# A change to a kernel

A Trainium2 kernel in Tile. Each change is traced through the code before it is run; then its result is given, and at the end why.

## The inputs

From the reference program:

~~~python
D_MODEL = 1024
BATCH = 1
SEQ = 1024
DEPTH = 1
HEAD_DIM = 64
NSA_HEADS = 8
NSA_KV_HEADS = 2
SWA_HEADS = 8
SWA_KV_HEADS = 2
CMP_BLOCK = 32
CMP_STRIDE = 16
CMP_HIDDEN = 256
SLC_BLOCK = 64
N_SELECT = 16
NSA_WINDOW = 512
SWA_WINDOW = 128
Q_BLOCK = 128
RMS_EPS = 1e-6
NEG = -1e30
BIG = 1e30
NSA_WIDTH = NSA_HEADS * HEAD_DIM
SWA_WIDTH = SWA_HEADS * HEAD_DIM
KV_NSA = NSA_KV_HEADS * HEAD_DIM
KV_SWA = SWA_KV_HEADS * HEAD_DIM
SPLIT_SIZES = (NSA_WIDTH, 2 * KV_NSA, 2 * KV_NSA, 2 * KV_NSA, 3 * NSA_HEADS, NSA_WIDTH,
               SWA_WIDTH, 2 * KV_SWA, SWA_WIDTH, 2 * D_MODEL)
D_IN = sum(SPLIT_SIZES)
kernel_name = 'hybrid_nsa_swa_sink_gated_block'
_drawn_inputs = setup_inputs
def setup_inputs(seed: int = 0) -> dict:
    key = jax.random.key(seed)
    ks = jax.random.split(key, 20)
    D, L, dh = D_MODEL, DEPTH, HEAD_DIM
    nrm = lambda k, shape, fan: jax.random.normal(k, shape, jnp.float32) * (fan ** -0.5)
    return {
        'x': jax.random.normal(ks[0], (BATCH, SEQ, D), jnp.float32),
        'c': jax.random.normal(ks[1], (BATCH, D), jnp.float32),
        'w_ada': nrm(ks[2], (L, D, 3 * D), D) * 0.5,
        'b_ada': 0.01 * jax.random.normal(ks[3], (L, 3 * D), jnp.float32),
        'g_pre': 1.0 + 0.05 * jax.random.normal(ks[4], (L, D), jnp.float32),
        'g_post': 1.0 + 0.05 * jax.random.normal(ks[5], (L, D), jnp.float32),
        'w_in': nrm(ks[6], (L, D, D_IN), D),
        'pe_cmp_k': 0.02 * jax.random.normal(ks[7], (L, CMP_BLOCK, dh), jnp.float32),
        'pe_cmp_v': 0.02 * jax.random.normal(ks[8], (L, CMP_BLOCK, dh), jnp.float32),
        'w_cmp_k1': nrm(ks[9], (L, CMP_BLOCK * dh, CMP_HIDDEN), CMP_BLOCK * dh),
        'w_cmp_k2': nrm(ks[10], (L, CMP_HIDDEN, dh), CMP_HIDDEN),
        'w_cmp_v1': nrm(ks[11], (L, CMP_BLOCK * dh, CMP_HIDDEN), CMP_BLOCK * dh),
        'w_cmp_v2': nrm(ks[12], (L, CMP_HIDDEN, dh), CMP_HIDDEN),
        'w_o_nsa': nrm(ks[13], (L, NSA_WIDTH, D), NSA_WIDTH),
        'w_o_swa': nrm(ks[14], (L, SWA_WIDTH, D), SWA_WIDTH),
        'w_out': nrm(ks[15], (L, D, D), D),
        'sinks': jax.random.normal(ks[16], (L, SWA_HEADS), jnp.float32),
    }
def setup_inputs(seed=0):
    import zlib
    import numpy as np
    out = dict(_drawn_inputs(seed))
    spreads = {}
    factors = {'b_ada': 4.259, 'pe_cmp_k': 64.0, 'pe_cmp_v': 8.0}
    for name, (base, spread) in spreads.items():
        noise = np.random.default_rng([zlib.crc32(name.encode()), seed]).standard_normal(out[name].shape)
        drawn = base * np.exp(spread * noise) if base else spread * noise
        out[name] = __import__('jax').numpy.asarray(drawn.astype(out[name].dtype))
    for name, factor in factors.items():
        out[name] = (out[name] * factor).astype(out[name].dtype)
    return out
~~~

## The kernel

This version passes the check below. Parts that the changes do not touch are left out, as marked.

~~~python
from contextlib import ExitStack
import concourse.bass as bass
import concourse.tile as tile
from concourse import mybir
from concourse.masks import make_identity
F32 = mybir.dt.float32
F32R = mybir.dt.float32r
AF = mybir.ActivationFunctionType
ALU = mybir.AluOpType
PSUM = bass.MemoryType.PSUM
DRAM = bass.MemoryType.DRAM
P = 128
D = 1024
S = 1024
HS = 512
KC = D // P
NT = S // P
EPS = 1e-6
LATE = (0.5, 0.5)
LAG = 4
WARM = (7, 6, 3, 1, 1)
WBUFS = 6
AHEAD = 3
PRIO = 1500
BIGF = 3.0e38
OFF_QA, OFF_KC, OFF_VC, OFF_KS, OFF_VS, OFF_KW, OFF_VW = 0, 512, 640, 768, 896, 1024, 1152
OFF_GN, OFF_ZA, OFF_QB, OFF_KB, OFF_VB, OFF_ZB, OFF_MG = 1280, 1304, 1816, 2328, 2456, 2584, 3096
def w_blocks():
    names, cols = [], []
    def add(name, pieces):
        names.append(name)
        cols.append(pieces)
    add("KB", [(OFF_KB, 128)])
    add("KCR", [(OFF_KC, 128)])
    add("VCR", [(OFF_VC, 128)])
    for g in range(2):
        for p in range(2):
            add(f"QB{g}{p}", [(OFF_QB + (2 * g + p) * 128, 128)])
    for g in range(2):
        for p in range(2):
            add(f"QA{g}{p}", [(OFF_QA + (2 * g + p) * 128, 128)])
        add(f"KA{g}", [(OFF_KS + 64 * g, 64), (OFF_KW + 64 * g, 64)])
    for k in range(4):
        add(f"ZA{k}", [(OFF_ZA + k * 128, 128)])
    for k in range(4):
        add(f"ZB{k}", [(OFF_ZB + k * 128, 128)])
    for m in range(8):
        add(f"MA{m}", [(OFF_MG + m * 128, 128)])
        add(f"MB{m}", [(OFF_MG + 1024 + m * 128, 128)])
    return names, cols
W_NAMES, W_COLS = w_blocks()
PAIRS = [("ZA0", "ZA1"), ("ZA2", "ZA3")] + [(f"MA{2 * m}", f"MA{2 * m + 1}") for m in range(4)] + [(f"MB{m + 4}", f"MB{m}") for m in range(4)]
NP = len(PAIRS)
# ... lines 54 to 59 stand in the diff
def hybrid_kernel(tc, io, out):
    nc = tc.nc
    es = ExitStack()
    main = es.enter_context(tc.tile_pool(name="main", bufs=1))
    wp = es.enter_context(tc.tile_pool(name="wp", bufs=2))
    sm = es.enter_context(tc.tile_pool(name="sm", bufs=1, side="right"))
    dram = es.enter_context(tc.tile_pool(name="dram", bufs=1, space=DRAM))
    ps = es.enter_context(tc.tile_pool(name="ps", bufs=1, space=PSUM))
    BANKS = {"s": 3, "pt": 2, "pv": 1, "pj": 2}
    def bank(tag):
        return ps.tile([P, 512], F32, tag=tag, name=f"b_{tag}", bufs=BANKS[tag])
    last = {}
    def chain(tag, ins):
        if tag in last and last[tag].ins.engine == ins.ins.engine:
            tc.add_manual_dep(
                ins.ins, last[tag].ins.name,
                mybir.DependencyInfo(mybir.DependencyClass.NoSync, mybir.DependencyReason.DATA), reason=tag)
        last[tag] = ins
    marks = []
    hold = [None]
    ended = []
    done = [0.0]
    owed = []
    def mark(ins, columns):
        for o in [o for o in owed if o[0] <= done[0]]:
            after(ins, o[1])
            owed.remove(o)
        marks.append((done[0], ins))
        done[0] += columns / 2400
    def held(at):
        return next((ins for d, ins in reversed(marks) if d <= at), marks[0][1])
    def after(ins, other):
        tc.add_manual_dep(
            ins.ins, other.ins.name,
            mybir.DependencyInfo(mybir.DependencyClass.NoSync, mybir.DependencyReason.DATA), reason="pace")
    cyc = [0]
    def anybank():
        order = ["s", "pt", "pj", "s", "pv", "pt", "s", "pj"]
        cyc[0] += 1
        return bank(order[cyc[0] % 8])
    main.tile([P, 96], F32, name="pad")
    ident = main.tile([P, P], F32, name="ident")
    make_identity(nc, ident)
    ones = main.tile([P, P], F32, name="ones")
    nc.vector.memset(ones, 1.0)
    neg1 = sm.tile([P, 1], F32, name="neg1")
    nc.vector.memset(neg1, -0.5)
    smalls = sm.tile([P, 64], F32, name="smalls")
    nc.scalar.dma_start(smalls, io["smalls"])
    g_pre, b_sh, b_sc, b_gt = (smalls[:, 8 * k : 8 * k + 8] for k in range(4))
    g_post = smalls[:, 32:40]
    nsink = sm.tile([P, 8], F32, name="nsink")
    nc.vector.tensor_scalar(nsink, smalls[:, 40:48], -1.0, None, ALU.mult)
    cvalid = smalls[:, 48:49]
    mod = sm.tile([P, 24], F32, name="mod")
    amod = sm.tile([P, 8], F32, name="amod")
    gates = sm.tile([P, NT, 3, 2, 4], F32, name="gates")
    hh = [[main.tile([P, HS], F32R, name=f"hh{k}", tag=f"hh{k}_{n}") for n in range(2)] for k in range(KC)]
    hl = [[main.tile([P, HS], F32R, name=f"hl{k}", tag=f"hl{k}_{n}") for n in range(2)] for k in range(KC)]
    o_dram = [dram.tile([P, S], F32, name=f"od{k}", tag=f"od{k}") for k in range(8)]
    KH = KC // 2
    s_dram = [{n: dram.tile([P, KH, P], F32, name=f"s{n}{p}", tag=f"s{n}{p}") for n in ("S1", "S2", "S3", "S4")}
              for p in range(NP)]
    x_dram, u_dram, e_dram = ([dram.tile([P, HS], F32, name=f"{n}d{p}", tag=f"{n}d{p}") for p in range(NP)]
# ... lines 124 to 129 left out
    def raw_half(src, shape=(P, KH, P)):
        raw = wp.tile(shape, F32, name="wraw", tag="wraw", bufs=3)
        chain("wraw", nc.sync.dma_start(raw, src))
        return raw, shape
    cast_count = [0]
    def split_half(raw, shape, low=None):
        wh = wp.tile(shape, F32R, name="wh", tag="wh", bufs=WBUFS)
        wl = wp.tile(shape, F32R, name="wl", tag="wl", bufs=WBUFS)
        if low is None and hold[0] is None and not ended:
            cast_count[0] += 1
            if cast_count[0] < 3:
                after(ins := nc.vector.tensor_copy(wh, raw), last["dve"])
                last["cast"] = ins
            else:
                after(ins := nc.scalar.copy(wh, raw), last["act"])
# ... lines 145 to 147 left out
        if low is None:
# ... lines 149 to 153 left out
    def load_half(src, shape=(P, KH, P), low=None):
        return split_half(*raw_half(src, shape), low=low)
    def load_block_raw(name):
        src = io["w_blk"][W_IDX[name]]
        return [raw_half(src[:, KH * j : KH * j + KH, :]) for j in range(2)]
    def load_block(name, low=None):
        return [split_half(*raw, low=low) for raw in load_block_raw(name)]
    def proj_half(w, half, get, between=None):
        t = get()
        for kc in range(KC):
            mid = between() if between and kc == 2 else None
            if mid:
                after(mid, ins)
            wh, wl = (x[:, kc % KH, :] for x in w[kc // KH])
            ins = nc.tensor.matmul(t, lhsT=wh, rhs=hh[kc][half], start=(kc == 0), stop=False)
            if mid:
                after(ins, mid)
            if kc == 0:
                chain("pj", ins)
                if hold[0] is not None:
                    after(ins, hold[0])
# ... lines 175 to 181 left out
    def v_products(half, k, i, t, w):
        sl = slice(i * P, i * P + P)
# ... lines 184 to 194 left out
    def in_turn(products, between=(), at=2):
        for n in range(3):
            if n == at:
# ... lines 198 to 217 left out
    def form_gates(half):
        ge = gates[:, 4 * half : 4 * half + 4].rearrange("p i b g r -> p (i b g r)")
        after(nc.scalar.activation(ge, ge, AF.Exp, scale=-1.0), last["act"])
# ... lines 221 to 231 left out
    with tc.tile_pool(name="pro", bufs=1, reuse_waits="tile") as pro:
        def load(tile, src):
            chain("ld", nc.sync.dma_start(tile, src))
# ... lines 235 to 254 left out
        def keep_warm(n):
            for _ in range(n):
# ... lines 257 to 259 left out
        def adapt_high(half, k, src, t):
            sc, sh = (amod if half == 0 else mod[:, 8:])[:, k : k + 1], mod[:, k : k + 1]
            act(nc.scalar.activation(hh[k][half], src, AF.Identity, bias=sh, scale=sc))
            act(nc.scalar.activation(t, src, AF.Identity, bias=sh, scale=sc))
# ... lines 264 to 275 left out
        was = [new_wa() for _ in range(4)]
        rows = [pro.tile([P, D], F32, name="xr", tag="xr", bufs=4) for _ in range(4)]
        raws = [pro.tile([P, 408 + 384], F32, name="wfr", tag="wfr", bufs=2) for _ in range(2)]
# ... lines 279 to 286 left out
        def load_ada(blk):
# ... lines 288 to 290 left out
            for n in range(parts):
                ns = slice(n * D // parts, (n + 1) * D // parts)
# ... lines 293 to 305 left out
        with tc.high_priority():
# ... lines 307 to 341 left out
            for n in range(2):
                ns = slice(n * HS, n * HS + HS)
# ... lines 344 to 375 left out
        src = io["w_blk"][W_IDX["VCR"]]
        raw_v, xn = [], []
        for j in range(2):
            raw_v.append(raw_half(src[:, KH * j : KH * j + KH, :]))
# ... lines 380 to 408 left out
        sp = bank("s")
        tk = proj_half(wk, 0, lambda: bank("pv"))
        tv = proj_half(wv, 0, lambda: bank("pt"), lambda: nc.tensor.matmul(sp, lhsT=ones, rhs=dg, start=True, stop=True))
        rstd = pro.tile([P, HS], F32, name="rstd", tag="rstd", bufs=1)
        act(nc.scalar.copy(rstd, sp))
# ... lines 414 to 425 left out
            adapt_low(1, k, xs1[k])
    kq = attn_es.enter_context(tc.tile_pool(name="kq", bufs=1, reuse_waits="tile"))
    vc2 = kq.tile([P, 2, 2, 2, 64], F32R, name="vc2")
    Q = {}
    K = {}
    def q_block(mixer, g, p, half, w, t=None, act=lambda i: i, dve=lambda i: i):
        if t is None:
            t = proj_half(w, half, lambda: bank("pj"))
        for r in range(2):
            h = 4 * g + 2 * p + r
            qs = -(2.0 ** (h + 1)) / 8.0
            q = kq.tile([P, HS], F32R, name="q", tag="q", bufs=8)
            src = t[64 * r : 64 * r + 64, :]
            hi, lo = q[64 * r : 64 * r + 64, :], q[64 - 64 * r : 128 - 64 * r, :]
            chain("q", act(nc.scalar.mul(hi, src, qs)))
            dve(nc.vector.scalar_tensor_tensor(lo, src, qs, hi.bitcast(F32), ALU.mult, ALU.subtract))
            Q[(mixer, h, half)] = q
    def k_block(keys, half, w, t=None, act=lambda i: i, dve=lambda i: i):
        if t is None:
            t = proj_half(w, half, lambda: bank("pj"))
        for r in range(2):
            src = t[64 * r : 64 * r + 64, :]
            pre, tag, bufs = (P, "kts", 8) if keys[r][0] == "slc" or half else (0, "kt", 6)
            khp = kq.tile([P, pre + HS], F32R, name="kh", tag=tag, bufs=bufs)
            klp = kq.tile([P, pre + HS], F32R, name="kl", tag=tag, bufs=bufs)
            kh, kl = khp[:, pre:], klp[:, pre:]
            hi, lo = kh[64 * r : 64 * r + 64, :], kl[64 * r : 64 * r + 64, :]
            chain(tag, act(nc.scalar.copy(hi, src)))
            if pre and keys[r][0] != "slc":
                before = K[(keys[r], 0)]
                for to, was in zip((khp, klp), before):
                    after(nc.sync.dma_start(to[:, :P].bitcast(F32), was[:, HS - P :].bitcast(F32)), last["pj"])
            elif pre:
                nc.scalar.copy(khp[:, pre - 64 : pre], kc2[:, 0, keys[r][1], :].bitcast(F32))
                nc.scalar.copy(klp[:, pre - 64 : pre], kc2[:, 1, keys[r][1], :].bitcast(F32))
            dve(nc.vector.tensor_tensor(lo, src, hi.bitcast(F32), ALU.subtract))
            o0, o1 = 64 - 64 * r, 128 - 64 * r
            nc.sync.dma_start(kh[o0:o1, :].bitcast(F32), hi.bitcast(F32))
            nc.sync.dma_start(kl[o0:o1, :].bitcast(F32), lo.bitcast(F32))
            K[(keys[r], half)] = (khp, klp)
    def q_fills(mixer, g, half):
        return [lambda p=p: q_block(mixer, g, p, half, load_block(f"Q{mixer}{g}{p}")) for p in range(2)]
    def k_fills(mixer, g, half):
        if mixer == "B":
            return [lambda: k_block([("swa", 0), ("swa", 1)], half, load_block("KB"))]
        return [lambda: k_block([("slc", g), ("win", g)], half, load_block(f"KA{g}"))]
    z_count = [0]
    def z_out(name, half, t):
        if half == 0:
            spilled[name] = dram.tile([P, S], F32, name=f"sp_{name}", tag=f"sp_{name}")
        z_count[0] += 1
        if hold[0] is None and z_count[0] % 3:
            sp = kq.tile([P, HS], F32, name="sp", tag="kt", bufs=6)
        else:
            sp = kq.tile([P, HS], F32, name="sp", tag="sp", bufs=1)
        nc.scalar.activation(sp, t, AF.Tanh, scale=0.5)
        nc.vector.scalar_tensor_tensor(sp, sp, 1.0, t, ALU.add, ALU.mult)
        nc.sync.dma_start(spilled[name][:, half * HS : half * HS + HS], sp)
    def store(dst, tile):
        nc.sync.dma_start(dst, tile)
    def half_of(name, half):
# ... lines 487 to 518 stand in the diff
    def raw_half_product(p, j, w, get, between=None):
        t = get()
        for kc in range(KH):
            hi, lo = hh[KH * j + kc][0], hl[KH * j + kc][0]
            ins = nc.tensor.matmul(t, lhsT=w[0][:, kc, :], rhs=hi, start=(kc == 0), stop=False)
            if kc == 0:
                chain("pj", ins)
                if hold[0] is not None:
                    after(ins, hold[0])
                if between:
                    between(ins)
            nc.tensor.matmul(t, lhsT=w[0][:, kc, :], rhs=lo, start=False, stop=False)
            ins = nc.tensor.matmul(t, lhsT=w[1][:, kc, :], rhs=hi, start=False, stop=(kc == KH - 1))
        return t, ins
    def z_steps(names, pairs):
        def in_turn_with(ins):
            for earlier in ("mlp", "z"):
                if earlier in last:
                    after(ins, last[earlier])
        blocks = names + [PAIRS[p][0] for p in pairs]
        w = load_block(blocks[0])
        for n, name in enumerate(names):
            for half in range(2):
                t = bank(("s", "pj")[z_count[0] % 2])
                for kc in range(KC):
                    wh, wl = (x[:, kc % KH, :] for x in w[kc // KH])
                    ins = nc.tensor.matmul(t, lhsT=wh, rhs=hh[kc][half], start=(kc == 0), stop=False)
                    if kc == 0:
                        chain("pj", ins)
                    if kc in (0, 4):
                        in_turn_with(ins)
                    nc.tensor.matmul(t, lhsT=wh, rhs=hl[kc][half], start=False, stop=False)
                    ins = nc.tensor.matmul(t, lhsT=wl, rhs=hh[kc][half], start=False, stop=(kc == KC - 1))
                    if kc == 3:
                        yield ins
                last["z"] = ins
                z_out(name, half, t)
                if half == 0 and n + 1 < len(blocks):
                    following = load_block(blocks[n + 1])
                yield ins
            w = following
        for n, p in enumerate(pairs):
            ends = raw_ends(p)
            if len(names) + n + 1 < len(blocks):
                following = load_block(blocks[len(names) + n + 1])
            for j in range(2):
                t, ins = raw_half_product(p, j, w[j], lambda: bank(("s", "pj")[j]), in_turn_with)
                last["z"] = ins
                ends[j](t)
                yield ins
            w = following
    spilled = {}
    vb = [bank("s") for _ in range(3)]
    for k in range(KC):
        in_turn([v_products(1, k, i, vb[i], vw_all[k]) for i in range(3)])
    k_block([("swa", 0), ("swa", 1)], 0, None, fb[0], act, dve)
    t = bank("pj")
    for k in range(KC):
        in_turn([v_products(1, k, 3, t, vw_all[k])])
    v_out(4, vb[0])
    v_out(5, vb[1])
    v_out(6, vb[2])
# ... lines 581 to 587 left out
    def z_step():
        n = len(z_done)
        z_done.append(next(zs))
        for f in z_work.pop(n, []):
            after(f(), z_done[n])
    def at_mark(n, f):
        z_work.setdefault(n, []).append(f)
    def input_sums(k):
        t = {}
        def fetch(name, kk):
            t[name] = kq.tile([P, HS], F32R, name="q", tag="q", bufs=8).bitcast(F32)
            return nc.sync.dma_start(t[name], h_dram[kk])
        def whole(name, kk):
            t[name] = kq.tile([P, HS], F32R, name="q", tag="q", bufs=8).bitcast(F32)
# ... lines 602 to 606 left out
        for n, f in ((0, lambda: fetch("12", k)), (0, lambda: fetch("22", k + 4)), (0, lambda: whole("11", k)),
                     (1, lambda: whole("21", k + 4)), (1, lambda: form("22", "22", "12", ALU.subtract)),
# ... lines 609 to 615 left out
    def gate_half(h):
        def get():
            gate_c["raw"] = kq.tile([P, HS], F32, name="cg", tag="kt", bufs=6)
# ... lines 619 to 624 left out
    with tc.tile_pool(name="c1", bufs=1, reuse_waits="tile") as c1:
        flats = []
        def gate_sums(n):
            h, j, row = n // 4, n % 4, []
            start = 1 + 5 * (n // 2) + 2 * (n % 2)
            def fetch():
                if n % 2:
                    row.append(c1.tile([P, 2, HS], F32, name="gr", tag="craw", bufs=2))
                else:
                    row.append(kq.tile([P, 2, HS], F32, name="gr", tag="DC"))
                src = io["w_adaT"][(16 + 2 * j) * P : (18 + 2 * j) * P, h * HS : h * HS + HS]
                return nc.scalar.dma_start(row[0], src.rearrange("(r p) t -> p r t", r=2))
# ... lines 637 to 651 left out
        raws = [c1.tile([P, 16, 64], F32, name="craw", tag="craw", bufs=2) for _ in range(2)]
# ... lines 653 to 658 left out
        def blocks_of(side):
            raw = raws[side]
            pe = sm.tile([P, 16], F32, name="pe", tag="pe", bufs=2)
            after(nc.scalar.dma_start(pe, io["peT"][side]), last["act"])
            flat = c1.tile([P, 16, P], F32, name="flat", tag="flat", bufs=1)
            nc.gpsimd.memset(flat[:, :, 126:], 0.0)
            for g in range(2):
                rg = raw[64 * g : 64 * g + 64]
                for j in range(2):
                    ins = nc.scalar.copy(flat[64 * j : 64 * j + 64, :, 63 * g : 63 * g + 63], rg[:, :, j : j + 63])
                    after(ins, last["act"])
            ins = nc.vector.tensor_tensor(
                flat[:, :, :126], flat[:, :, :126], pe.unsqueeze(2).broadcast_to([P, 16, 126]), ALU.add)
            after(ins, last["cast"])
            flats.append(flat)
        split_flats = {}
        def split_flat(side, j):
            part = flats[side][:, 8 * j : 8 * j + 8]
            fh, fl = (c1.tile([P, 8, P], F32R, name=f"{x}{j}", tag=f"{x}{j}", bufs=1) for x in ("fh", "fl"))
            after(nc.scalar.copy(fh, part), z_done[-1])
            after(nc.vector.tensor_tensor(fl, part, fh.bitcast(F32), ALU.subtract), last["cast"])
            split_flats[side, j] = fh, fl
        def mlp(side):
# ... lines 682 to 687 left out
            for n in range(8):
                raw = c1.tile([P, HS], F32, name="w1raw", tag="w1raw", bufs=3)
                chain("w1raw", nc.scalar.dma_start(raw, io["w1"][side, n]))
                w1h, w1l = (kq.tile([P, P + HS], F32R, name="w1", tag="kts", bufs=8)[:, :HS] for _ in range(2))
# ... lines 692 to 694 left out
                for l in (2 * n, 2 * n + 1):
                    h, lo = (x[:, l % 2 * 256 : l % 2 * 256 + 256] for x in (w1h, w1l))
                    ins = nc.tensor.matmul(t[:, :256], lhsT=fh[:, l % 8, :], rhs=h, start=(l == 0), stop=False)
                    if l == 2 * n:
                        after(ins, z_done[-1])
# ... lines 700 to 716 left out
        def mlp_end(side, he):
            t = bank("pt")
            for k in range(2):
                ins = nc.tensor.transpose(t[:, k * P : k * P + 126], he[:126, k * P : k * P + P], ident[:126, :126])
                after(ins, z_done[-1])
# ... lines 722 to 726 left out
            if side == 0:
                w2 = c1.tile([P, 2, P], F32, name="w2k", tag="w2")
                nc.scalar.dma_start(w2, io["w2k"])
                for k in range(2):
                    ins = nc.tensor.matmul(
                        t[:, :126], lhsT=w2[:, k, :], rhs=h1T[:, k, :], start=(k == 0), stop=(k == 1))
                    after(ins, z_done[-1])
# ... lines 734 to 738 left out
            else:
                w2 = c1.tile([P, 2, 64], F32, name="w2v", tag="w2")
                nc.scalar.dma_start(w2, io["w2v"])
                for g in range(2):
                    for k in range(2):
# ... lines 744 to 746 left out
                        after(ins, z_done[-1])
# ... lines 748 to 756 left out
        zs = z_steps([f"ZB{b}" for b in range(4)], RAW[0])
        for _ in range(4):
# ... lines 759 to 771 left out
    def pair_sums(p, get):
# ... lines 773 to 775 left out
        def load(when):
            quads.extend(get(when))
        def step(name, to, x, y, op_, when):
            after(nc.gpsimd.tensor_tensor(quads[to], quads[x], quads[y], op_), held(when))
            nc.sync.dma_start(s_dram[p][name].rearrange("p k t -> p (k t)"), quads[to])
        return [load] + [lambda when, f=f: step(*f, when) for f in steps]
    nc.vector.tensor_tensor(amod, mod[:, 16:24], g_post, ALU.mult)
    DC = kq.tile([P, S], F32, name="DC", tag="DC")
    after(nc.scalar.dma_start(DC, io["DC"]), last["cast"])
    at = attn_es.enter_context(tc.tile_pool(name="at", bufs=1, reuse_waits="tile"))
    tables = {}
    def load_tables(mixer):
        tab = at.tile([P, HS + P], F32, name="tab", tag="tab", bufs=1)
# ... lines 789 to 796 left out
        for half in range(2):
# ... lines 798 to 801 left out
    pieces = []
    def pump():
        while pieces and pieces[0][0] <= done[0]:
            at, f = pieces.pop(0)
            with tc.high_priority(offset=-PRIO):
                f(at)
    cmp_scores = {}
    pcs = []
    for n in range(4):
        pcs.append(at.tile([P, P], F32, name=f"pc{n}", tag=f"pc{n}"))
# ... lines 812 to 816 left out
    def scores(mixer, g, i, br):
        half, qo = i // 4, (i % 4) * P
# ... lines 819 to 824 left out
        else:
# ... lines 826 to 833 left out
            elif br == "slc" and i % 4 == 3:
                h0, b0, _ = parts.pop()
# ... lines 836 to 840 left out
            if br == "slc":
                minc = sm.tile([P, 4], F32, name="minc", tag="minc", bufs=2)
                pairs = [pc_pair() for _ in range(2)]
                rowc = [pairs[r // 2][:, 64 * (r % 2) : 64 * (r % 2) + 63] for r in range(4)]
                cmp_scores[(g, i)] = minc, rowc, pairs
        tag, width = {
            "slc": ("ps", S), "win": ("pw", 640), "cmp": ("pc", 0), "swa": ("ps", S + 4)}[br]
        for r in range(4):
            h = 4 * g + r
            pump()
            if len(rows) < 4:
                q = Q[(mixer, h, half)][:, qo : qo + P]
                if br != "swa" or r == 0:
                    row = whole_row = at.tile([P, width], F32, name=tag, tag=tag, bufs=4)
# ... lines 855 to 861 left out
                for c, (kh_half, b0, nb) in enumerate(parts):
                    sp = bank("s")
# ... lines 864 to 879 left out
                    ins = nc.tensor.matmul(sp[:, :n_in], lhsT=q, rhs=rh, start=True, stop=False)
                    chain("s", ins)
                    mark(ins, 2 * n_in)
                    nc.tensor.matmul(sp[:, :n_in], lhsT=q, rhs=rl, start=False, stop=True)
# ... lines 884 to 889 left out
                    ins = nc.vector.tensor_tensor_reduce(
                        out=row[:, off : off + w], in0=sp[:, pre : pre + w], in1=dist, scale=2.0 ** -(h + 1),
# ... lines 892 to 894 left out
                    if pre:
                        nc.vector.tensor_tensor_reduce(
                            out=rowc[r], in0=sp[:, :63], in1=tables["DCMP"][:, 56 - 8 * i : 119 - 8 * i],
# ... lines 898 to 914 left out
    def weigh_pairs(g, pairs, pv):
# ... lines 916 to 922 left out
        ph = at.tile([P, 512], F32R, name="ph", tag="ph", bufs=2)[:, :256]
        pl = at.tile([P, 512], F32R, name="pl", tag="pl", bufs=2)[:, :256]
        nc.scalar.copy(ph, t[:, :256])
        nc.vector.tensor_tensor(pl, t[:, :256], ph.bitcast(F32), ALU.subtract)
        heads = pv.rearrange("d (p r q) -> d r p q", p=2, r=2)
        for n, part in enumerate((ph, pl)):
            for r in range(2):
                nc.tensor.matmul(
                    heads[:, r], lhsT=vc2[:, r, g].rearrange("p a d -> p (a d)"), rhs=part,
                    start=False, stop=(n == 1 and r == 1))
    def weigh(mixer, g, i, br, tiles, pv, first, last):
# ... lines 934 to 939 left out
        for n, (off, v) in enumerate(todo):
# ... lines 941 to 948 left out
            ph = at.tile([P, 512], F32R, name="ph", tag="ph", bufs=2)
            pl = at.tile([P, 512], F32R, name="pl", tag="pl", bufs=2)
# ... lines 951 to 956 left out
    def finish(mixer, g, i, pv):
        if mixer == "B":
            end = g == 1 and i == NT - 1
            zt = at.tile([64, 512], F32, name="zb", tag="pw", bufs=4)
            ot = at.tile([64, 512], F32, name="ob", tag="zt" if end else "pw", bufs=1 if end else 4)
            zt = zt.rearrange("d (r t) -> d r t", r=4)
        else:
            zt = at.tile([64, 4, P], F32, name="zt", tag="zt", bufs=1)
            ot = at.tile([64, 512], F32, name="ot", tag="ot", bufs=1)
        ps_ = [p for p in range(2) if mixer == "B" or i >= GATED[g][p][0] and i < GATED[g][p][1]]
        for p in ps_:
            src = spilled[f"Z{mixer}{2 * g + p}"]
            chain("zt", nc.sync.dma_start(
                zt[:, 2 * p : 2 * p + 2, :], src.rearrange("(r d) t -> d r t", r=2)[:, :, i * P : i * P + P]))
        nc.scalar.copy(ot, pv[64:128, :])
        nc.vector.tensor_tensor(ot, pv[0:64, :], ot, ALU.add)
        if ps_:
            cs = slice(256 * ps_[0], 256 * ps_[-1] + 256)
            nc.gpsimd.tensor_tensor(ot[:, cs], ot[:, cs], zt.rearrange("d r t -> d (r t)")[:, cs], ALU.mult)
        for p in range(2):
            dst = o_dram[(4 if mixer == "B" else 0) + 2 * g + p]
# ... lines 978 to 980 left out
    class Weights:
        def __init__(self, src):
            self.src, self.w = src, None
        def load(self):
            if self.w is None:
                self.w = load_half(self.src)
            return self.w
    class Part:
        def __init__(self, weights, rhs, first=None, out=None, before=None):
            self.weights, self.rhs, self.first, self.out, self.before = weights, rhs, first, out, before
            self.stop = out is not None
            self.then = None
        def piece(self, k, at, ahead):
            if k == 0:
                for p in ahead:
                    p.weights.load()
                hold[0] = held(at - AHEAD)
                if self.before:
                    self.before()
                if self.first is None:
# ... lines 1001 to 1003 left out
            hold[0] = held(at - AHEAD)
            wh, wl = self.weights.load()
            rhs = self.rhs()
            for kc in (2 * k, 2 * k + 1):
                hi, lo = rhs[kc]
                ins = nc.tensor.matmul(
                    self.t, lhsT=wh[:, kc, :], rhs=hi, start=(self.first is None and kc == 0), stop=False)
                if kc == 2 * k:
                    chain("pj", ins)
                    after(ins, hold[0])
# ... lines 1014 to 1016 left out
            owed.append((at + LAG, ins))
# ... lines 1018 to 1028 left out
        for half in halves:
# ... lines 1030 to 1032 left out
    class Late:
        def __init__(self, p):
            self.p = p
        def whole(self):
# ... lines 1037 to 1045 left out
    def set_load(name, j, half):
        sets[name] = res = []
        for k in range(KH):
            kk = KH * j + k
            pair = [main.tile([P, HS], F32R, name=f"{x}t{kk}", tag=f"{x}{kk}_{half}") for x in ("hh", "hl")]
            nc.sync.dma_start(pair[1].bitcast(F32), t_dram[name][k])
            res.append(pair)
    def set_form(name, ks):
        for k in ks:
            hi, lo = sets[name][k]
            after(nc.scalar.copy(hi, lo.bitcast(F32)), hold[0])
            nc.gpsimd.tensor_tensor(lo, lo.bitcast(F32), hi.bitcast(F32), ALU.subtract)
    def paced_form(name, k, at):
        hold[0] = held(at)
        set_form(name, (k,))
    def ahead_of(part, f):
        was = part.before
        def both():
            f()
            if was:
                was()
        part.before = both
    def t_set(name):
        return lambda: sets[name]
    def behind(part, f):
        part.then = f
    def raw_products(ps_):
        res = []
        for p in ps_:
            a = PAIRS[p][0]
            keep, whole_ = raw_ends(p)
            res += [Part(Weights(quarter_of(a, 0)), h_set(0, 0), None, keep),
                    Part(Weights(quarter_of(a, 1)), h_set(1, 0), None, whole_)]
        return res
    def turned_products(p):
        a = PAIRS[p][0]
        c = {}
        def keep(t):
            c["y"] = kq.tile([P, HS], F32, name="acc", tag="kt", bufs=6)
            nc.scalar.copy(c["y"], t)
        def whole_(t):
            x = kq.tile([P, HS], F32, name="acc", tag="kt", bufs=6)
            nc.scalar.copy(x, t)
            store(x_dram[p], x)
            nc.gpsimd.tensor_tensor(c["y"], c["y"], x, ALU.add)
            store(half_of(a, 0), c["y"])
        return (Part(Weights(quarter_of(a, 0)), h_set(0, 0), None, whole_),
                Part(Weights(quarter_of(a, 1)), h_set(1, 0), None, keep))
    def fresh(src):
        t = kq.tile([P, HS], F32, name="acc", tag="kt", bufs=6)
        nc.sync.dma_start(t, src)
        return t
    def middle_products(p, apart=False):
        a = PAIRS[p][0]
        c = {}
        def get():
            c["u"] = fresh(x_dram[p])
        def out_u(t):
            nc.vector.tensor_tensor(c["u"], c["u"], t, ALU.add)
            store(u_dram[p], c["u"])
        def out_e(t):
            c["e"] = kq.tile([P, HS], F32, name="acc", tag="kt", bufs=6)
            nc.vector.tensor_tensor(c["e"], c["u"], t, ALU.add)
            store(e_dram[p], c["e"])
        def out_c(t):
            sp = kq.tile([P, HS], F32, name="sp", tag="sp", bufs=1)
            nc.vector.tensor_tensor(sp, c["e"], t, ALU.add)
            settle(a, 1, sp, c["e"])
        def again():
            c["u"] = fresh(u_dram[p])
        return [Part(Weights(s_dram[p]["S2"]), t_set("T2"), None, out_u, get),
                Part(Weights(s_dram[p]["S1"]), t_set("T1"), None, out_e, again if apart else None),
                Part(Weights(s_dram[p]["S4"]), h_set(1, 1), None, out_c)]
    def last_products(p):
# ... lines 1120 to 1136 stand in the diff
        def get(when):
            res = []
            for name in PAIRS[p]:
                t = at.tile([P, S], F32, name="ps", tag="ps", bufs=4)
                after(nc.sync.dma_start(t.rearrange("p (k t) -> p k t", k=KC), io["w_blk"][W_IDX[name]]), held(when))
                res += [t[:, :HS], t[:, HS:]]
            return res
        return pair_sums(p, get)
    def paced_sums(p):
        def get(when):
            a11, a12 = (kq.tile([P, HS], F32, name="sa", tag="kts", bufs=8) for _ in range(2))
            a21, a22 = (kq.tile([P, HS], F32, name="sb", tag="kt", bufs=6) for _ in range(2))
            for n, t in ((2, a21), (3, a22), (0, a11), (1, a12)):
                after(nc.sync.dma_start(t.rearrange("p (k t) -> p k t", k=KH), quarter_of(PAIRS[p][n // 2], n % 2)),
                      held(when))
            return a11, a12, a21, a22
        return pair_sums(p, get)
    late = [Late(p) for p in RAW[1]]
    n_late = len(late)
    late_done = [0]
    units = [("B", 0), ("B", 1), ("A", 0), ("A", 1)]
    whole = []
    for mixer, g in units:
        columns = 0
        for i in range(NT):
            for br in ["swa"] if mixer == "B" else ["slc", "win", "cmp"]:
                nb = {"swa": min(i, 1), "slc": i, "win": min(i, 4), "cmp": 0}[br] + 1
                columns += 1650 if br == "cmp" else 2048 * nb + 8 * (nb * P + 64 * (br == "slc"))
        whole.append(columns / 2400)
    for u, (mixer, g) in enumerate(units):
        if g == 0:
            load_tables(mixer)
        begun = done[0]
        brs = ["swa"] if mixer == "B" else ["slc", "win", "cmp"]
        tasks = [(i, br) for i in range(NT) for br in brs]
        nt = len(tasks)
        at_step = {}
        def spread(fs, lo, hi):
            for n, f in enumerate(fs):
                at_step.setdefault(int(lo + (hi - lo) * n / len(fs)), []).append(f)
        if mixer == "B":
            own = [] if u == 1 else k_fills(mixer, g, 1)
            spread(own + q_fills(mixer, g, 1), 0, 3 * nt // 8)
            m2, g2 = units[u + 1]
            nk = k_fills(m2, g2, 0) if m2 == "A" else []
            spread(nk + q_fills(m2, g2, 0), nt // 2, nt)
            for n, p in enumerate(SUMS[u]):
                for f, share in zip(late_sums(p), (0.12, 0.3, 0.35, 0.4, 0.45)):
                    pieces.append((begun + whole[u] * (share + 0.42 * n), f))
            pieces.sort(key=lambda x: x[0])
        else:
            if u == 2:
                line = raw_products(RAW[2][:1]) + plan_k(g, 1) + plan_q("A", g, 1)
                q0, q1 = (parts(f"QA1{p}", [0], lambda name, half, t, p=p: q_block("A", 1, p, half, None, t), (1, 0))
                          for p in range(2))
                k1 = parts("KA1", [0], lambda name, half, t: k_block([("slc", 1), ("win", 1)], half, None, t), (1, 0))
                z0, z1 = turned_products(RAW[2][1])
                line += q0 + [z1, q1[0], k1[0], q1[1], k1[1], z0]
                behind(k1[0], lambda: set_load("T2", 1, 0))
                behind(z0, lambda: set_load("T1", 0, 0))
                mids = [middle_products(p, True) for p in range(NMID)]
                at0 = len(line)
                line += [m[0] for m in mids] + sum((m[1:] for m in mids), [])
                for name, first in (("T2", at0 - 1.2), ("T1", at0 + 2)):
                    for k in range(KH):
                        pieces.append((begun + whole[u] * (first + 0.3 * k) / len(line),
                                       lambda at, name=name, k=k: paced_form(name, k, at)))
                for n, p in enumerate(SUMS[u]):
                    for f, share in zip(paced_sums(p), (0.0, 0.05, 0.07, 0.09, 0.11)):
                        pieces.append((begun + whole[u] * (share + 0.085 * n + 0.1), f))
            else:
                line = plan_k(g, 1) + plan_q("A", g, 1)
                behind(line[-1], lambda: set_load("T3", 0, 1))
                e = [last_products(p) for p in range(NP - 4)]
                for p in range(NMID, NP):
                    line += middle_products(p)
                    if p == NMID + 1:
                        line += [f[0] for f in e[:2]]
                behind(line[-1], lambda: set_load("T4", 1, 1))
                for n, p in enumerate(SUMS[u]):
                    for f, share in zip(paced_sums(p), (0.0, 0.05, 0.07, 0.09, 0.11)):
                        pieces.append((begun + whole[u] * (share + 0.12 * n + 0.16), f))
                at4 = len(line)
                line += [f[0] for f in e[2:]] + [f[1] for f in e]
                for name, first in (("T3", 8.5), ("T4", at4 + 2.6)):
# ... lines 1222 to 1236 stand in the diff
                    f.before = None
            for n, f in enumerate(line):
                ahead = line[n : n + 1 + LOOK]
                for k in range(2):
                    pieces.append((begun + whole[u] * (n + k / 2) / len(line),
                                   lambda at, f=f, k=k, ahead=ahead: f.piece(k, at, ahead)))
            pieces.sort(key=lambda x: x[0])
        prev = None
        pvs = {}
        def second(task):
            i, br, tiles = task
            if br == brs[0]:
                pvs[i] = bank("pv")
            weigh(mixer, g, i, br, tiles, pvs[i], br == brs[0], br == brs[-1])
            if br == brs[-1]:
                finish(mixer, g, i, pvs.pop(i))
        for n, (i, br) in enumerate(tasks):
            with tc.high_priority(offset=PRIO):
                if br == "cmp":
                    second(prev)
                    tiles = scores(mixer, g, i, br)
                else:
                    tiles = scores(mixer, g, i, br)
                    if prev:
                        second(prev)
            prev = (i, br, tiles)
            hold[0] = held(done[0] - AHEAD)
            for f in at_step.get(n, []):
                f()
            now = done[0] - begun
            while mixer == "B":
                part = ((late_done[0] + 0.5) / n_late - sum(LATE[:u])) / LATE[u]
                if part > 1 or part * whole[u] > now:
                    break
                hold[0] = held(begun + part * whole[u] - AHEAD)
                late.pop(0).whole()
                late_done[0] += 1
        with tc.high_priority(offset=PRIO):
            second(prev)
        for at, f in pieces:
            f(at)
        pieces.clear()
    hold[0] = None
    ended.append(True)
    attn_es.close()
    with tc.tile_pool(name="ot", bufs=1, reuse_waits="tile") as op:
        oh, ol = {}, {}
        def tmp(tag, bufs=2):
            return op.tile([P, HS], F32, name=tag, tag=tag, bufs=bufs)
        def heads_out(k):
            oh[k] = op.tile([P, S], F32R, name=f"oh{k}", tag=f"oh{k}")
            ol[k] = op.tile([P, S], F32R, name=f"ol{k}", tag=f"ol{k}")
            for half in range(2):
                sl = slice(half * HS, half * HS + HS)
                od = tmp("t1", 3)
                nc.sync.dma_start(od, o_dram[k][:, sl])
                nc.scalar.copy(oh[k][:, sl], od)
                nc.vector.tensor_tensor(ol[k][:, sl], od, oh[k][:, sl].bitcast(F32), ALU.subtract)
        for k in range(4, 8):
            heads_out(k)
        def merge_gate(name, half, dst):
            nc.sync.dma_start(dst, spilled[name][:, half * HS : half * HS + HS])
# ... lines 1299 to 1310 left out
        for n, p in enumerate(range(NP - 4, NP)):
            b = PAIRS[p][1]
            if n < 2:
                both_ = op.tile([P, S], F32, name="sgm", tag=f"ol{3 - n}")
# ... lines 1315 to 1317 left out
            nc.sync.dma_start(e, e_dram[p])
            nc.sync.dma_start(y, u_dram[p])
# ... lines 1320 to 1328 left out
        def gated(m, c, side, emit):
# ... lines 1330 to 1334 left out
            for half in range(2):
                sl = slice(half * HS, half * HS + HS)
# ... lines 1337 to 1348 left out
        ya = [op.tile([P, 4, S], F32, name=f"ym{j}", tag=f"ym{j}") for j in range(2)]
        W = {}
        def w_set(name, k, src, places):
            a, b = places
            W[name, k] = a, b
            return nc.scalar.copy(a, src), nc.gpsimd.tensor_tensor(b, src, a.bitcast(F32), ALU.subtract)
        def w_rows(k):
            rs = [op.tile([P, HS], F32, name="r", tag="r", bufs=7) for _ in range(2)]
# ... lines 1357 to 1359 left out
        def of_h(s, k):
            j, n = (4 * s + k) // 2, (4 * s + k) % 2
            return [main.tile([P, HS], F32R, name=f"{x}w{j}", tag=f"{x}{j}_{n}") for x in ("hh", "hl")]
# ... lines 1363 to 1365 left out
        lo_, hi_ = slice(0, HS), slice(HS, S)
# ... lines 1367 to 1398 left out
        def last_set():
            for k in range(4):
                raw = wp.tile([P, HS], F32, name="wraw", tag="wraw", bufs=3)
                nc.sync.dma_start(raw, io["w_out"][(k + 4) * P : (k + 5) * P, lo_])
                for ins, tag in zip(w_set("B21", k, raw, of_heads(f"oh{k}")), ("high", "pool")):
                    after(ins, last[tag])
# ... lines 1405 to 1413 left out
        def split_rows(src, eng):
            a = wp.tile([P, 4, P], F32R, name="wh", tag="wh", bufs=WBUFS)
            b = wp.tile([P, 4, P], F32R, name="wl", tag="wl", bufs=WBUFS)
            chain("high", nc.scalar.copy(a, src))
            chain("vector" if eng is nc.vector else "pool", eng.tensor_tensor(b, src, a.bitcast(F32), ALU.subtract))
            return a, b
        sums = {}
        def row_set(p, name):
            down, up = slice(p * P, p * P + P), slice(HS + p * P, HS + p * P + P)
# ... lines 1423 to 1437 left out
        def product(t, a, name, cols=slice(0, HS)):
            for k in range(4):
                bh, bl = (w[:, cols] for w in W[name, k])
# ... lines 1441 to 1444 left out
            for k in range(4):
                nc.tensor.matmul(t, lhsT=a[1][:, k, :], rhs=W[name, k][0][:, cols], start=False, stop=(k == 3))
        begun_rows = {}
        def rows_part(i, j, n, y):
            ns = slice(n * HS, n * HS + HS)
# ... lines 1450 to 1512 left out
        jk = [tmp("r", 7) for _ in range(2)]
        spare = [[ca[0][:, 0, :], ca[0][:, 1, :], ca[1][:, 0, :], ca[1][:, 1, :]],
                 [tmp("r", 7), tmp("r", 7), ca[2][:, 0, :], ca[2][:, 1, :]]]
        xrs = [tmp("r", 7) for _ in range(3)]
# ... lines 1517 to 1519 left out
        for step, (p, n, wn) in enumerate(todo):
            sets_to(step + 3)
            X, Y, V, Z = spare[p % 2]
            if step == len(todo) - 1:
                a = ready.pop((p, n))
                for m in range(2):
                    ms = slice(m * 256, m * 256 + 256)
# ... lines 1527 to 1572 left out
def kernel(**inputs):
# ... lines 1574 to 1579 left out
    cols = []
    for pieces in W_COLS:
        cols.append(np.concatenate([np.arange(a, a + n) for a, n in pieces]))
    w_blk = np.stack([w_in[:, c].reshape(KC, P, P).transpose(1, 0, 2) for c in cols])
    vcols = np.concatenate([np.arange(a, a + n) for a, n in
                            ((OFF_VS, 128), (OFF_VW, 128), (OFF_VB, 128), (OFF_GN, 24))])
    fcols = np.concatenate([vcols] + [cols[W_IDX[n]] for n in ("KB", "QB00", "QB01")])
# ... lines 1587 to 1599 left out
    j = np.arange(S)[None, :]
# ... lines 1601 to 1635 left out
    io = {k[3:]: nc.dram_tensor(k, v.shape, mybir.dt.from_np(v.dtype), kind="ExternalInput").ap()
          for k, v in arrays.items()}
    out = nc.dram_tensor("out_0", (S, D), F32, kind="ExternalOutput").ap()
# ... lines 1639 to 1641 left out
    return r.results[0]["out_0"].reshape(1, S, D)
~~~

## The check

Each version is built for the chip and then run in the instruction-level simulator with its race detector on. The run must end, and the outputs must be finite and agree with the reference within bounds. A version can fail by a data race, a semaphore race, a deadlock, NaN or inf, wrong values, a read of memory that it has not written, or a refusal by the build. The simulator fills memory that was never written with NaN and refuses most reads of bytes that still belong to an earlier tile. Tile gives a tile its slot at its first write; tiles of one tag take their slots in the order in which the code first writes them, while other ready work may be reordered; a deadlock over slots is found when the kernel is built.

## Change 1, to the kernel above

~~~diff
--- before.py
+++ after.py
@@ -54,6 +54,7 @@
 RAW = ((2, 3, 4, 5), (0, 1, 6, 7), (8, 9))
 SUMS = ((0, 1), (2, 3), (4, 5, 6, 7), (8, 9))
 NMID = 4
+AT_ONCE = (("ZA1", 0), ("ZA1", 1), ("ZA3", 0))
 GATED = (((0, 4), (8, 8)), ((0, 8), (6, 8)))
 LOOK = 3
 W_IDX = {n: i for i, n in enumerate(W_NAMES)}
@@ -487,32 +488,37 @@
         if name not in spilled:
             spilled[name] = dram.tile([P, S], F32, name=f"sp_{name}", tag=f"sp_{name}")
         return spilled[name][:, half * HS : half * HS + HS]
+    def of_queries(src):
+        t = kq.tile([P, HS], F32R, name="hd", tag="q", bufs=8).bitcast(F32)[:, : src.shape[-1]]
+        nc.sync.dma_start(t, src)
+        return t
+    def heads_of(name, half):
+        if (name, half) in AT_ONCE:
+            return of_queries(o_dram[int(name[2])][:, half * HS : half * HS + HS])
     def gate_heads(k, cols, z, o):
-        src = o_dram[k][:, cols]
-        nc.sync.dma_start(o, src)
         nc.gpsimd.tensor_tensor(o, o, z, ALU.mult)
-        nc.sync.dma_start(src, o)
-    def settle(name, half, tile, th=None):
+        nc.sync.dma_start(o_dram[k][:, cols], o)
+    def settle(name, half, tile, th=None, heads=None):
         if name.startswith("Z"):
             if th is None:
                 th = kq.tile([P, HS], F32, name="acc", tag="kt", bufs=6)
             nc.scalar.activation(th, tile, AF.Tanh, scale=0.5)
             nc.vector.scalar_tensor_tensor(tile, th, 1.0, tile, ALU.add, ALU.mult)
-            if (name, half) in (("ZA1", 0), ("ZA1", 1), ("ZA3", 0)):
-                gate_heads(int(name[2]), slice(half * HS, half * HS + HS), tile, th)
+            if heads is not None:
+                gate_heads(int(name[2]), slice(half * HS, half * HS + HS), tile, heads)
                 return
         store(half_of(name, half), tile)
     def raw_ends(p):
         c = {}
         def keep(t):
-            c["x"] = kq.tile([P, HS], F32, name="acc", tag="kt", bufs=6)
+            if hold[0] is None and p == RAW[0][0]:
+                c["x"] = kq.tile([P, HS], F32, name="sp", tag="sp", bufs=1)
+            else:
+                c["x"] = kq.tile([P, HS], F32, name="acc", tag="kt", bufs=6)
             nc.scalar.copy(c["x"], t)
             store(x_dram[p], c["x"])
         def whole_(t):
-            if hold[0] is None and p % 2:
-                sp = kq.tile([P, HS], F32, name="acc", tag="kt", bufs=6)
-            else:
-                sp = kq.tile([P, HS], F32, name="sp", tag="sp", bufs=1)
+            sp = c["x"] if hold[0] is None else kq.tile([P, HS], F32, name="sp", tag="sp", bufs=1)
             nc.vector.tensor_tensor(sp, c["x"], t, ALU.add)
             settle(PAIRS[p][0], 0, sp, c["x"])
         return keep, whole_
@@ -1120,17 +1126,17 @@
         b = PAIRS[p][1]
         c = {}
         def get():
-            c["e"], c["u"] = fresh(e_dram[p]), fresh(u_dram[p])
+            c["e"], c["u"], c["o"] = fresh(e_dram[p]), fresh(u_dram[p]), heads_of(b, 1)
         def out_7(t):
             nc.vector.tensor_tensor(c["u"], c["u"], t, ALU.add)
             store(u_dram[p], c["u"])
             nc.vector.tensor_tensor(c["e"], c["e"], t, ALU.add)
-            settle(b, 1, c["e"])
+            settle(b, 1, c["e"], None, c["o"])
         def again():
-            c["u"] = fresh(u_dram[p])
+            c["u"], c["o"] = fresh(u_dram[p]), heads_of(b, 0)
         def out_4(t):
             nc.vector.tensor_tensor(c["u"], c["u"], t, ALU.add)
-            settle(b, 0, c["u"])
+            settle(b, 0, c["u"], None, c["o"])
         return [Part(Weights(s_dram[p]["S3"]), t_set("T3"), None, out_7, get),
                 Part(Weights(quarter_of(b, 1)), t_set("T4"), None, out_4, again)]
     def late_sums(p):
@@ -1222,15 +1228,14 @@
                     for k in range(KH):
                         pieces.append((begun + whole[u] * (first + 0.35 * k) / len(line),
                                        lambda at, name=name, k=k: paced_form(name, k, at)))
-                def earlier_heads(k, cols):
-                    def f(at):
-                        n = cols.stop - cols.start
-                        z, o = (kq.tile([P, HS], F32, name="acc", tag="kt", bufs=6)[:, :n] for _ in range(2))
-                        after(nc.sync.dma_start(z, spilled[f"ZA{k}"][:, cols]), held(at))
-                        gate_heads(k, cols, z, o)
-                    return f
-                pieces.append((begun + whole[u] * 0.52, earlier_heads(0, slice(HS, S))))
-                pieces.append((begun + whole[u] * 0.67, earlier_heads(3, slice(HS, HS + 256))))
+                def earlier_heads(k, cols, when):
+                    got = []
+                    def read(at):
+                        got.extend(of_queries(src[:, cols]) for src in (spilled[f"ZA{k}"], o_dram[k]))
+                    pieces.append((begun + whole[u] * (when - 0.05), read))
+                    pieces.append((begun + whole[u] * when, lambda at: gate_heads(k, cols, *got)))
+                earlier_heads(0, slice(HS, S), 0.55)
+                earlier_heads(3, slice(HS, HS + 256), 0.69)
             for n, f in enumerate(line[1:]):
                 if f.before:
                     ahead_of(line[n], f.before)
~~~

### Trace

1. The diff, in order.
 - `AT_ONCE` names the three (name, half) pairs that `settle` had inline.
 - `of_queries` and `heads_of` read DRAM into [128, 512] tiles of tag "q" (bufs=8, F32R viewed as F32). `gate_heads` no longer loads the heads; it multiplies and stores. `settle` gains `heads`.
 - `raw_ends`: while `hold[0] is None`, `keep` uses "sp" for p == 2 and "kt" otherwise, and `whole_` sums in place in `c["x"]`.
 - `last_products`: `get` and `again` also fetch `c["o"]`.
 - `earlier_heads` becomes two pieces: a read at `when - 0.05` and a gate at `when`. The times change from 0.52 and 0.67 to 0.50/0.55 and 0.64/0.69.

2. `raw_ends`. With hold None only the pairs of `RAW[0]` = (2, 3, 4, 5) run, and their first names are MA*. For these `settle` only stores `sp`. `c["x"]` is copied from PSUM, stored to `x_dram`, then `tensor_tensor(sp, c["x"], t, ALU.add)` rewrites it in place; Tile orders that write after the DMA's read. Input and output coincide exactly, and only one tensor input is PSUM. With hold set, the separate "sp" tile remains and `c["x"]` serves as `th`, as before. Sound.

3. Does `settle` still gate the right heads? `PAIRS[0]` ends in ZA1 and `PAIRS[1]` in ZA3. `heads_of(b, 1)` gives a tile for ZA1 and None for ZA3; `heads_of(b, 0)` gives tiles for both. For the MB pairs the result is None and `settle` stores. `settle(a, ...)` in `middle_products` has a = ZA0, ZA2 and so on, none in `AT_ONCE`. The three cases match.

4. Is `c["o"]` overwritten too soon? `again` for pair p is moved to the part in front of `e[p][1]`. In the line, `e[0][0]` and `e[1][0]` stand among the middle parts, and the second parts all follow `e[5][0]`. So `out_7` of pair 0 has used its tile before `again` replaces the entry. Holds.

5. Are there "q" slots? In unit 3 the ring holds four A1 half-0 queries and four half-1 queries. The half-0 ones are last read in scores at i = 3. Per unit, slc costs 3072(i+1)+512 columns, win 3072(min(i,4)+1), cmp 1650. Total: 114688 + 92160 + 13200 = 220048. The sum through i = 3 is 32768 + 30720 + 6600 = 70088, or 31.9%; the last half-0 scores come a little before that. Taking `plan_k` and `plan_q` as about six parts (their bodies are left out), the line has about 36 parts and the first `get` falls near part 11, about 30%. After that at most a few head tiles are live over four freed slots. No slot cycle shows.

6. Are the new operands legal? `of_queries` uses `nc.sync.dma_start` with no dtype change. GpSimd multiplies two SBUF tiles. The narrow case takes `[:, :256]` on both. Fine.

7. `earlier_heads(0, slice(HS, S), 0.55)` reads at 0.50. `o_dram[0]` belongs to g = 0, finished in unit 2. `spilled["ZA0"]` half 1 comes from the pair-0 middle products, which stand in the unit-2 line (`range(NMID)`). All written earlier.

8. `earlier_heads(3, slice(HS, HS + 256), 0.69)` reads at 0.64. `o_dram[3]` is g = 1, p = 1, written by `finish("A", 1, i, pv)` in this same unit. Columns 512:768 are i = 4 and i = 5. `spilled["ZA3"]` half 1 comes from `e[1][0]`, near part 13 of 36, so it is ready. Question: has `finish` for i = 5 been traced by then?

9. The order of calls. For task (6, slc) the code runs `tiles = scores(...)` and then `if prev: second(prev)` with prev = (5, cmp). That `second` calls `finish(..., 5, ...)`. So `finish` for i = 5 comes after all four heads of `scores(6, slc)`, and `scores` calls `pump()` at each head.

10. The value of `done[0] - begun` there. Through i = 5: slc 3072*21 + 6*512 = 67584; win 3072*20 = 61440; cmp 6*1650 = 9900; sum 138924. The weighing of (5, cmp) is still owed, so about 137274, or 62.4%. One head of `scores(6, slc)` marks 2*(7*128+64) = 1920 columns.
 - r = 0: 137274, 62.4%
 - r = 1: 139194, 63.3%
 - r = 2: 141114, 64.1%
 - r = 3: 143034, 65.0%

 The threshold 0.64*220048 = 140831 is crossed at r = 2, and at r = 3 by 2203 columns. The old threshold, 0.67*220048 = 147433, is not reached in any of these pumps, so the old read came after `finish(5)`. The marks inside the weighing lie in omitted lines; `whole` is their printed total.

11. The effect. The read piece traces the DMA of `o_dram[3][:, 512:768]` into a "q" tile before the store of columns 640:768. Tile takes dependences in traced order, so the later store waits for this read, not the reverse. The 128 columns of i = 5 have had no writer: `o_dram` tiles are allocated once, and finishes for i = 0 to 4 write other columns. The simulator's fill there is NaN.

12. After that `finish(5)` stores the true heads. At 0.69 `gate_heads` multiplies the early copy by z and stores it to `o_dram[3][:, 512:768]`. If the read is let through, NaN replaces rows 640 to 767 of those heads, and `heads_out` with the final product carries them to the output. Tile orders all of these accesses, so no race arises.

13. Weighing. The buffer changes hold; the read that moved earlier outruns its producer. If the omitted weighing marks run well below the `whole` estimate, the read would fall after `finish(5)` and the version would pass. On the printed numbers it does not. The forecast is unwritten DRAM read as NaN, which turns up in the products and the output; a refusal naming the unwritten read is the second possibility.

Verdict before the run: it produces NaN or inf (chance of passing: 24 in 100).

### Result

The version produced NaN or inf.

~~~text
NonfiniteError: od3_121 has 16384 nan elements, 50%
~~~

## Trying a fix

Steps 10 and 11 found this: `od3` is `o_dram[3]`, and the read at `when - 0.05`, 0.64, takes 128 × 256 = 32768 elements. The unwritten 128 columns of i = 5 make the 16384 NaN, 50%. `earlier_heads(3, slice(HS, HS + 256), 0.69)` must read after `finish` for i = 5.

~~~diff
--- before.py
+++ after.py
@@ -1236,5 +1236,5 @@
                     pieces.append((begun + whole[u] * when, lambda at: gate_heads(k, cols, *got)))
                 earlier_heads(0, slice(HS, S), 0.55)
-                earlier_heads(3, slice(HS, HS + 256), 0.69)
+                earlier_heads(3, slice(HS, HS + 256), 0.72)
             for n, f in enumerate(line[1:]):
                 if f.before:
~~~

The read moves to 0.67, or 147433 columns. The last pump before `finish` for i = 5 stands near 144954, and the kernel before the change read these heads at 0.67 and passed. The two "q" tiles keep their gap of 0.05 and should be free before the `again` reads, likely near 0.8. The remaining risk is a fault in the last stretch that the NaN stop hid, or another order of slots. Chance of passing: 87 in 100.

The patched version passed the check.

The run confirms that reading at 0.67 and gating at 0.72 removes the NaN and that the output passes, a chip not having been run. It cures the fault: the read is now traced after the store of i = 5. That order still rests on the pace alone, and part of the pace is marked in left-out lines. It gives up only the earlier times 0.64 and 0.69; the split and the "q" tiles stay. "0.67, or 147433 columns" should be 147432. The place of the `again` reads was an estimate over left-out lines.

## Why change 1 failed

Tile orders accesses to a tensor as they are traced, so a read traced before its producer's store is never made to wait for it. That rule comes from how Tile tracks accesses, and the NaN fill from the check. Before the change only the pace protected these lines: the single read at 0.67 lay beyond the roughly 146604 columns reached once `finish` for i = 5 was traced.

A chip would be harmed (not run). Tile orders by traced accesses, so the read would take leftover DRAM bytes. `gate_heads` would then store them, multiplied, over the correct heads.

The trace in hindsight. The forecast was right by its stated cause. Steps 8 to 11 decided it, and they hold but for one number in step 10 that changes nothing. Two steps have slips: step 3 says "MB pairs" where `last_products` runs only for pairs 0 to 5, so the None cases beside ZA3 half 1 are the MA pairs 2 to 5; and step 10's 147433 should be 147432. The place of the store rested on left-out lines of `finish`, and the marks inside weighing on the `whole` estimate; the message supports both. Step 5's "about six parts" was a guess. Step 13's expectation that NaN turns up in the output did not hold, since the check stopped at the heads' tensor. The patched version, with the same buffers, settles the "q" slot doubt and the `raw_ends` aliasing for the simulator.

To carry over. When a paced read is moved earlier, find the last `pump()` before the last store to any column it covers is traced, and check that the pace there has not yet reached the read's threshold.
